# A change to a kernel

A Trainium2 kernel in Tile for eight cores. Each change is traced through the code before it is run; then its result is given, and at the end why.

## The inputs

From the reference program:

~~~python
D_MODEL = 1024
BATCH = 1
SEQ = 512
DEPTH = 2
GRID_W = 64
CTX_LEN = 256
N_MIXERS = 2
N_HEADS = 16
QK_NOPE_DIM = 64
QK_ROPE_DIM = 32
V_HEAD_DIM = 64
Q_LORA_RANK = 512
KV_LORA_RANK = 256
ROPE_THETA = 10000.0
Q_BLOCK = 128
CONV_WIDTH = 31
N_EXPERTS = 64
TOP_K = 6
N_GROUPS = 8
TOPK_GROUPS = 4
EXPERT_DIM = 256
SHARED_DIM = 256
ROUTED_SCALE = 2.5
EXPERT_BLOCK = 128
NORM_EPS = 1e-6
kernel_name = "hybrid_mla_conformer_moe_dit"
_drawn_inputs = setup_float32
def setup_float32(seed: int = 0) -> dict:
    key = jax.random.key(0)
    ks = iter(jax.random.split(key, 40))
    f32 = jnp.float32
    D = D_MODEL
    n_mla = (DEPTH + N_MIXERS - 1) // N_MIXERS
    n_conv = DEPTH // N_MIXERS
    def nrm(shape, scale):
        return jax.random.normal(next(ks), shape, f32) * scale
    def gain(shape):
        return 1.0 + nrm(shape, 0.1)
    return {
        "x": nrm((BATCH, SEQ, D), 1.0),
        "c": nrm((BATCH, D), 1.0),
        "ctx": nrm((BATCH, CTX_LEN, D), 1.0),
        "c_ctx": nrm((D,), 1.0),
        "mod_w": nrm((DEPTH, D, 6 * D), 0.5 * D ** -0.5),
        "mod_b": nrm((DEPTH, 6 * D), 0.02),
        "norm_mix_w": gain((DEPTH, D)),
        "norm_ffn_w": gain((DEPTH, D)),
        "mla_wq_a": nrm((n_mla, D, Q_LORA_RANK), D ** -0.5),
        "mla_q_norm": gain((n_mla, Q_LORA_RANK)),
        "mla_wq_b": nrm((n_mla, Q_LORA_RANK, N_HEADS * (QK_NOPE_DIM + QK_ROPE_DIM)), Q_LORA_RANK ** -0.5),
        "mla_wkv_a": nrm((n_mla, D, KV_LORA_RANK + QK_ROPE_DIM), D ** -0.5),
        "mla_kv_norm": gain((n_mla, KV_LORA_RANK)),
        "mla_wkv_b": nrm((n_mla, KV_LORA_RANK, N_HEADS * (QK_NOPE_DIM + V_HEAD_DIM)), KV_LORA_RANK ** -0.5),
        "mla_wo": nrm((n_mla, N_HEADS * V_HEAD_DIM, D), (N_HEADS * V_HEAD_DIM) ** -0.5),
        "conv_pw1_w": nrm((n_conv, D, 2 * D), D ** -0.5),
        "conv_pw1_b": nrm((n_conv, 2 * D), 0.02),
        "conv_dw_w": nrm((n_conv, CONV_WIDTH, D), CONV_WIDTH ** -0.5),
        "conv_dw_b": nrm((n_conv, D), 0.02),
        "conv_norm_w": gain((n_conv, D)),
        "conv_norm_b": nrm((n_conv, D), 0.02),
        "conv_pw2_w": nrm((n_conv, D, D), D ** -0.5),
        "conv_pw2_b": nrm((n_conv, D), 0.02),
        "router_w": nrm((DEPTH, D, N_EXPERTS), D ** -0.5),
        "router_bias": nrm((DEPTH, N_EXPERTS), 0.01),
        "exp_w1": nrm((DEPTH, N_EXPERTS, D, EXPERT_DIM), D ** -0.5),
        "exp_w3": nrm((DEPTH, N_EXPERTS, D, EXPERT_DIM), D ** -0.5),
        "exp_w2": nrm((DEPTH, N_EXPERTS, EXPERT_DIM, D), EXPERT_DIM ** -0.5),
        "shared_w1": nrm((DEPTH, D, SHARED_DIM), D ** -0.5),
        "shared_w3": nrm((DEPTH, D, SHARED_DIM), D ** -0.5),
        "shared_w2": nrm((DEPTH, SHARED_DIM, D), SHARED_DIM ** -0.5),
        "final_norm_w": gain((D,)),
    }
def setup_float32(seed=0):
    import zlib
    import numpy as np
    out = dict(_drawn_inputs(seed))
    spreads = {}
    factors = {'conv_pw1_b': 4.622, 'conv_dw_b': 3.816, 'conv_norm_b': 4.478, 'conv_pw2_b': 3.299}
    for name, (base, spread) in spreads.items():
        noise = np.random.default_rng([zlib.crc32(name.encode()), seed]).standard_normal(out[name].shape)
        drawn = base * np.exp(spread * noise) if base else spread * noise
        out[name] = __import__('jax').numpy.asarray(drawn.astype(out[name].dtype))
    for name, factor in factors.items():
        out[name] = (out[name] * factor).astype(out[name].dtype)
    return out
def setup_inputs():
    return {k: jnp.asarray(v).astype(jnp.bfloat16) for k, v in setup_float32(0).items()}
~~~

## The kernel

This version passes the check below. Parts that the changes do not touch are left out, as marked.

~~~python
import numpy as np
import ml_dtypes
from concourse import mybir
import concourse.bass as bass
ALL8 = ("core_a", "core_b", "hbm")
BF = mybir.dt.bfloat16
F32 = mybir.dt.float32
I32 = mybir.dt.int32
ACT = mybir.ActivationFunctionType
OP = mybir.AluOpType
AX = mybir.AxisListType
RG = [list(range(8))]
EPS = 1e-6
PT = 22
def input_shard_spec():
    return {
        "x": (None, ALL8, None),
        "ctx": (None, ALL8, None),
        "mod_w": (None, None, ALL8),
        "mod_b": (None, ALL8),
        "mla_wq_b": (None, None, ALL8),
        "mla_wkv_b": (None, None, ALL8),
        "exp_w1": (None, ALL8, None, None),
        "exp_w3": (None, ALL8, None, None),
        "exp_w2": (None, ALL8, None, None),
        "conv_dw_w": (None, None, ALL8),
        "conv_dw_b": (None, ALL8),
    }
def _consts():
    ident = np.eye(128, dtype=np.float32)
    sel = np.zeros((128, 4, 64), np.float32)
    for P in range(128):
# ... lines 33 to 35 left out
    col = np.tile(np.arange(64, dtype=np.float32), 8)
# ... lines 37 to 40 left out
    scale = 96.0 ** -0.5
# ... lines 42 to 48 left out
    iota = np.tile(np.arange(1, 129, dtype=np.float32), (128, 1))
    big = np.concatenate([ident, sel.reshape(128, 256), tri, iota, qtab, qtab2], axis=1)
    return big.astype(ml_dtypes.bfloat16)
def _ktab():
    row = np.repeat(np.arange(8, dtype=np.float32), 64)
    col = np.tile(np.arange(64, dtype=np.float32), 8)
    inv = (10000.0 ** (-np.arange(0, 16, 2, dtype=np.float32) / 16)).astype(np.float32)
    ar, ac = row[:, None] * inv, col[:, None] * inv
    ang = np.concatenate([ar, ar, ac, ac], axis=-1).astype(np.float32)
    sgn = np.where(np.arange(32) % 16 < 8, -1.0, 1.0).astype(np.float32)
    t = np.zeros((8, 96, 64), np.float32)
    t[:, 0:64, 0:32] = np.cos(ang).reshape(8, 64, 32)
    t[:, 0:64, 32:64] = (np.sin(ang) * sgn).reshape(8, 64, 32)
    t[:, 64:96, 0:32] = 1.0
    return t.reshape(768, 64)
def kernel(tc, ins, outs):
    nc = tc.nc
    from contextlib import ExitStack
    with ExitStack() as es:
        _body(tc, nc, ins, outs, es)
def _body(tc, nc, ins, outs, es):
    V, S, G, T, SP = nc.vector, nc.scalar, nc.gpsimd, nc.tensor, nc.sync
    perm = es.enter_context(tc.sbuf_pool(name="perm", bufs=1))
    cur = [perm]
    stack = []
    def phase(name):
        if stack:
            stack.pop().close()
        from contextlib import ExitStack
        e = ExitStack()
        cur[0] = e.enter_context(tc.sbuf_pool(name=name, bufs=1, reuse_waits="tile"))
        stack.append(e)
    wpool = es.enter_context(tc.sbuf_pool(name="wexp", bufs=6))
    pp = es.enter_context(tc.psum_pool(name="ps", bufs=4))
    def sb(shape, dt, name, tag=None, bufs=None, p=None):
        return (p or cur[0]).tile(list(shape), dt, name=name, tag=tag or name, bufs=bufs or 1)
    def big(name):
        return pp.tile([128, 1024], F32, name=name, tag="big", bufs=2)
    def mid(shape, dt, name):
        return pp.tile(list(shape), dt, name=name, tag="mid", bufs=4)
# ... lines 89 to 91 left out
    def after(dma, *ops):
        for op in ops:
            tc.add_manual_dep(dma.ins, op.ins.name,
                              mybir.DependencyInfo(mybir.DependencyClass.Sync, mybir.DependencyReason.DATA),
                              reason="load order")
        return dma
    def rows(ap1d):
        return ap1d.rearrange("(n c) -> n c", c=128)
    def rows2(ap2d):
        return ap2d.rearrange("l (n c) -> (l n) c", c=128)
# ... lines 102 to 117 left out
    modw = []
    for l in range(2):
        t = sb([128, 8, 768], BF, f"modw{l}", tag="modw", p=perm)
        modw.append(t)
    def load_modw(l, *gate):
        src = ins["mod_w"][l].rearrange("(k p) n -> p k n", p=128)
        for k in range(0, 8, 4):
            after(SP.dma_start(out=modw[l][:, k:k + 4, :], in_=src[:, k:k + 4, :]), *gate)
    load_modw(0)
    ident = kc[:, 0:128]
    sel = kc[:, 128:384].rearrange("p (q m) -> p q m", q=4)
    tri = kc[:, 384:512]
    iota1 = kc[:, 512:640]
# ... lines 131 to 136 left out
    wqb = sb([128, 4, 2, 128], BF, "wqb")
# ... lines 138 to 140 left out
    wo = sb([128, 8, 1024], BF, "wo", p=perm)
    def load_att(*gate):
        wqsrc = ins["mla_wq_b"][0].rearrange("(k p) (h n) -> p k h n", p=128, h=2)
        b1 = ins["conv_pw1_b"][0].rearrange("(s n) -> s n", s=2)
        for o, i_ in ((wqa[:], ins["mla_wq_a"][0].rearrange("(k p) n -> p k n", p=128)),
                      (ktl[:], kten[bass.ds(pid * 96, 96), :]),
                      *((wkvb[:, :, s_, h, :], ins["mla_wkv_b"][0].rearrange("(k p) (h s n) -> p k h s n", p=128, h=2, s=2)[:, :, h, s_, :])
                        for s_ in range(2) for h in range(2)),
                      (wqb[:, :, 0, 0:96], wqsrc[:, :, 0, :]),
                      (wqb[:, :, 1, 64:128], wqsrc[:, :, 1, 0:64]),
# ... lines 151 to 161 left out
    for l in range(2):
# ... lines 163 to 167 left out
        shw.append((w1, w3, w2)); rwt.append(rw); rbias.append(rb)
    def load_shared(l, *gate):
        w1, w3, w2 = shw[l]
        for o, i_ in ((w1[:], ins["shared_w1"][l].rearrange("(k p) n -> p k n", p=128)),
                      (w3[:], ins["shared_w3"][l].rearrange("(k p) n -> p k n", p=128)),
                      (w2[:], ins["shared_w2"][l].rearrange("(k p) n -> p k n", p=128))):
            after(SP.dma_start(out=o, in_=i_), *gate)
    def load_expert(l, e, *gate):
        w1 = wpool.tile([128, 8, 256], BF, name=f"ew1_{l}_{e}", tag="ew1")
        w3 = wpool.tile([128, 8, 256], BF, name=f"ew3_{l}_{e}", tag="ew3")
        w2 = wpool.tile([128, 2, 1024], BF, name=f"ew2_{l}_{e}", tag="ew2")
        for t, n in ((w1, "exp_w1"), (w3, "exp_w3"), (w2, "exp_w2")):
            after(SP.dma_start(out=t[:], in_=ins[n][l, e].rearrange("(k p) n -> p k n", p=128)), *gate)
        return w1, w3, w2
    identf = sb([128, 128], F32, "identf", p=perm)
    V.tensor_copy(identf[:], ident)
    negh = sb([128, 1], F32, "negh", p=perm)
    ones_f = sb([128, 1], F32, "ones_f", p=perm)
    G.memset(ones_f[:], 1.0)
    G.memset(negh[:], -0.5)
    ones_c = sb([128, 128], BF, "ones_c", p=perm)
    G.memset(ones_c[:], 1.0 / 1024)
    ones1 = sb([1, 64], BF, "ones1", p=perm)
    G.memset(ones1[:], 1.0)
    def rstd_of(ss, n, D, name):
        t = sb([n, 1], F32, name + "_t", tag="rs_t", bufs=2)
        V.tensor_scalar(t[:], ss, 1.0 / D, EPS, op0=OP.mult, op1=OP.add)
        r = sb([n, 1], F32, name + "_r", tag="rs_r", bufs=2)
        G.tensor_tensor(r[:], t[:], negh[0:n, :], op=OP.pow)
        return r
    def rms_rstd(src, n, D, name):
        junk = sb([n, D], BF, name + "_j", tag="junk")
        ss = sb([n, 1], F32, name + "_s", tag="rs_s", bufs=2)
        S.activation(junk[:], src, ACT.Square, accum_out=ss[:])
        return rstd_of(ss[:], n, D, name)
    def resid(half_ps, g, xprev, name):
        xn = sb([64, 1024], F32, name, tag="xs", bufs=2, p=perm)
        ssq = sb([64, 2], F32, name + "_q", tag="ssq", bufs=2, p=perm)
        junk = sb([64, 1024], BF, name + "_k", tag="junk")
        for n in range(2):
            o, c_ = half_ps(n), slice(n * 512, n * 512 + 512)
            V.tensor_tensor(xn[:, c_], o, g[:, c_], op=OP.mult)
            V.tensor_tensor(xn[:, c_], xn[:, c_], xprev[:, c_], op=OP.add)
            S.activation(junk[:, c_], xn[:, c_], ACT.Square, scale=1.0 / 32.0, accum_out=ssq[:, n:n + 1])
        return xn, ssq
    def rstd_ms(ssq, name):
        t = sb([64, 1], F32, name + "_t", tag="rs_t", bufs=2)
        V.tensor_scalar(t[:], ssq[:, 0:1], ssq[:, 1:2], EPS, op0=OP.add, op1=OP.add)
        r = sb([64, 1], F32, name + "_r", tag="rs_r", bufs=2)
        G.tensor_tensor(r[:], t[:], negh[0:64, :], op=OP.pow)
        return r
# ... lines 219 to 253 left out
    def mv(l, chunk, v=0):
        return mods[l][:, chunk * 8:(chunk + 1) * 8, v]
    def scale_of(l, chunk, wcol, name, v=0):
        t = sb([128, 8], F32, name, tag="sc", bufs=3, p=perm)
        V.scalar_tensor_tensor(t[:], mv(l, chunk, v), 1.0, vT[:, wcol:wcol + 8], op0=OP.add, op1=OP.mult)
        return t
    gates = {}
    def do_gate(l, i, *gate):
        gI = sb([128, 8, 128], BF, f"gI{l}{i}", tag="gI")
        after(G.tensor_tensor(gI[:], ident.unsqueeze(1).to_broadcast([128, 8, 128]),
                              mv(l, (2, 5)[i]).unsqueeze(2).to_broadcast([128, 8, 128]), op=OP.mult), *gate)
        g = sb([64, 1024], BF, f"gate{l}{i}", tag="gate", bufs=3, p=perm)
        for h in range(2):
            ps = mid([64, 512], F32, f"gps{l}{i}{h}")
            T.matmul(ps[:], ones64[:], gI[:, 4 * h:4 * h + 4, :], start=True, stop=True)
            S.activation(g[:, h * 512:(h + 1) * 512], ps[:], ACT.Copy)
        gates[l, i] = g
    def spin(out, rhs, n, *gate):
        m, w = out.shape[0], out.shape[1]
        for i in range(n):
            after(T.matmul(out, ident[:, 0:m], rhs[:, 0:w], start=True, stop=True), *(gate if i == 0 else ()))
# ... lines 275 to 284 left out
    hps = pp.tile([128, 8, 96], BF, name="hps", tag="big", bufs=2)
    for k in range(8):
        T.transpose(hps[:, k, :], xh[:, k * 128:(k + 1) * 128], ident[0:96, 0:96])
    s1x = scale_of(0, 1, 28, "s1x", 0)
    s1c = scale_of(0, 1, 28, "s1c", 1)
# ... lines 290 to 292 left out
    for (a, b, sc_, v) in ((0, 64, s1x, 0), (64, 96, s1c, 1)):
        n = b - a
        V.tensor_tensor(hTf[:, :, a:b], hps[:, :, a:b], sc_[:].unsqueeze(2).to_broadcast([128, 8, n]), op=OP.mult)
        V.tensor_tensor(hT[:, :, a:b], hTf[:, :, a:b], mv(0, 0, v).unsqueeze(2).to_broadcast([128, 8, n]), op=OP.add)
    load_modw(1, got_mod[0])
    for half in (0, 1):
        o, i_ = 8 * half, 8 * (1 - half)
        S.activation(wkva[:, :, 288:320].rearrange("p k (b n) -> p k b n", b=2)[:, :, :, o:o + 8],
                     wkva[:, :, 256:288].rearrange("p k (b n) -> p k b n", b=2)[:, :, :, i_:i_ + 8], ACT.Copy)
        for h, pe in ((0, 64), (1, 0)):
            G.tensor_copy(wqb[:, :, h, pe + 32:pe + 64].rearrange("p k (b n) -> p k b n", b=2)[:, :, :, o:o + 8],
                          wqb[:, :, h, pe:pe + 32].rearrange("p k (b n) -> p k b n", b=2)[:, :, :, i_:i_ + 8])
    kvps = mid([96, 320], F32, "kvps")
    spin(kvps[:], modw[0][:, 0, :], 12, got_mod[0])
    for k in range(8):
        got_kv = T.matmul(kvps[:], hT[:, k, :], wkva[:, k, :], start=(k == 0), stop=(k == 7))
    qps = mid([64, 512], F32, "qps")
    for k in range(8):
        after(T.matmul(qps[:], hT[:, k, 0:64], wqa[:, k, :], start=(k == 0), stop=(k == 7)), *([got_kv] if k == 0 else []))
    rkv = rms_rstd(kvps[:, 0:256], 96, 256, "nkv")
    rq = rms_rstd(qps[:], 64, 512, "nq")
    ckv = sb([96, 384], BF, "ckv")
    V.tensor_scalar(ckv[:, 0:256], kvps[:, 0:256], rkv[:], None, op0=OP.mult)
    kk = sb([96, 64], F32, "kk")
    V.tensor_tensor(kk[:], kvps[:, 256:320], ktl[:], op=OP.mult)
    V.tensor_tensor(ckv[:, 256:384].rearrange("p (d c) -> p d c", d=4), kk[:, 0:32].unsqueeze(1).to_broadcast([96, 4, 32]),
                    kk[:, 32:64].unsqueeze(1).to_broadcast([96, 4, 32]), op=OP.add)
    lat = sb([128, 544], BF, "lat")
    tps = mid([128, 3, 96], BF, "tps")
    for k in range(3):
        T.transpose(tps[:, k, :], ckv[:, k * 128:(k + 1) * 128], ident[0:96, 0:96])
    for k in range(2):
        V.tensor_scalar(lat[:, 256 + 96 * k:352 + 96 * k], tps[:, k, :], vT[:, 48 + k:49 + k], None, op0=OP.mult)
# ... lines 326 to 329 left out
    for k in range(4):
        T.transpose(tq[:, k, :], cq[:, k * 128:(k + 1) * 128], ident[0:64, 0:64])
    got_q = V.tensor_tensor(lat[:, 0:256].rearrange("p (k t) -> p k t", k=4), tq[:],
                    vT[:, 44:48].unsqueeze(2).to_broadcast([128, 4, 64]), op=OP.mult)
    latA = sb([128, 8, 544], BF, "latA")
    with tc.collective(replica_groups=RG, shared_outs=[latA[:]], sems=2) as cc:
        r1, r2 = cc.sems
        cc.remote_dma_broadcast_einops(latA[:, :, 256:544], lat[:, 256:544], remote_sem=r1, repeat="R p f -> S p R f")
        cc.remote_dma_broadcast_einops(latA[:, :, 0:256], lat[:, 0:256], remote_sem=r2, repeat="R p f -> S p R f")
        cc.wait_inc(r1, 16, acquire=[latA[:, :, 256:544]])
        cc.wait_inc(r2, 16, acquire=[latA[:, :, 0:256]])
    def ckvT(k):
        return latA[:, :, 256 + 96 * k:352 + 96 * k]
# ... lines 343 to 347 left out
        after(SP.dma_start(out=rwt[l][:], in_=ins["router_w"][l].rearrange("(k p) n -> p k n", p=128)), got_lat)
        after(SP.dma_start(out=rbias[l][:], in_=ins["router_bias"][l:l + 1, :].to_broadcast([64, 64])), got_lat)
    after(SP.dma_start(out=wo[:], in_=ins["mla_wo"][0].rearrange("(k p) n -> p k n", p=128)), got_lat)
# ... lines 351 to 354 left out
    for half in range(2):
# ... lines 356 to 385 left out
    O = sb([128, 4, 128], BF, "O")
    def scores(h, qi):
        sp = big(f"sp{h}{qi}")
        for half in range(2):
            T.matmul(sp[:, half * 512:half * 512 + 384], qT[h][:, qi * 128:(qi + 1) * 128],
                     kT[h][:, half * 384:(half + 1) * 384], start=True, stop=True)
        spv = sp[:].rearrange("p (a b) -> p a b", a=2)[:, :, 0:384]
        nm = sb([128, 1], F32, f"nm{h}{qi}", tag="nm", bufs=3)
        V.tensor_reduce(nm[:], spv, axis=AX.XY, op=OP.max, negate=True)
        P = sb([128, 768], BF, f"P{h}{qi}", tag="P", bufs=3)
        sm = sb([128, 1], F32, f"sm{h}{qi}", tag="sm", bufs=3)
        S.activation(P[:].rearrange("p (a b) -> p a b", a=2), spv, ACT.Exp, bias=nm[:], accum_out=sm[:])
        return P, sm
# ... lines 399 to 411 left out
    def do_bias(l):
        ps = mid([64, 64], F32, f"bps{l}")
        for k in range(8):
            T.matmul(ps[:], mv(l, 3)[:, k:k + 1].to_broadcast([128, 64]), rwf[l][:, k, :], start=(k == 0), stop=(k == 7))
        t = sb([64, 64], F32, f"bR{l}", p=perm)
        V.tensor_copy(t[:], ps[:])
        u_ = sb([64, 64], F32, f"rb5{l}", p=perm)
        V.tensor_scalar(u_[:], rbias[l][:], 0.5, None, op0=OP.add)
        return t, u_
# ... lines 421 to 442 left out
    for qi in range(4):
        T.transpose(ot[:, qi, :], O[:, qi, :], ident)
    oT = sb([128, 8, 64], BF, "oT")
    got_o = V.tensor_copy(oT[:].rearrange("p s t -> p (s t)"), ot[:].rearrange("p q t -> p (q t)"))
    aT = sb([128, 8, 64], BF, "aT")
    with tc.collective(replica_groups=RG, shared_outs=[aT[:]], sems=1) as cc:
        (r,) = cc.sems
        cc.remote_dma_broadcast_einops(aT[:], oT[:], remote_sem=r, rearrange="R p S f -> S p R f")
        cc.wait_inc(r, 16, acquire=[aT[:]])
    aps = big("aps")
    spin(aps[0:64, 0:512], wo[:, 0, :], 4, got_o)
    def wo_half(n):
        o = aps[0:64, n * 512:(n + 1) * 512]
        for k in range(8):
            T.matmul(o, aT[:, k, :], wo[:, k, n * 512:(n + 1) * 512], start=(k == 0), stop=(k == 7))
        return o
    got_att = V.tensor_copy(sb([1, 1], BF, "aflag")[:], aT[0:1, 0, 0:1])
    ex0 += [load_expert(0, e, got_att) for e in range(2, 5)]
    xq = resid(wo_half, gates[0, 0], xt[0:64, :], "xa0")
    phase("moe0")
    got_hi = [None]
    def norm_T(xs_, ssq, l, sccol_chunk, shchunk, wcol, name, router=None):
        ps = mid([128, 8, 64], F32, name + "_ps")
        for k in range(8):
            T.transpose(ps[:, k, :], xs_[:, k * 128:(k + 1) * 128], identf[0:64, 0:64])
        sc_ = scale_of(l, sccol_chunk, wcol, name + "_sc")
        rs = rstd_ms(ssq, name)
        hsc = sb([128, 8, 64], F32, name + "_hs", tag="hsc")
        V.tensor_tensor(hsc[:], ps[:], sc_[:].unsqueeze(2).to_broadcast([128, 8, 64]), op=OP.mult)
        extra = router(hsc, rs) if router is not None else None
        rp = mid([128, 64], F32, name + "_rp")
        T.matmul(rp[:], rs[:].to_broadcast([64, 128]), identf[0:64, 0:64], start=True, stop=True)
        h32 = sb([128, 8, 64], F32, name + "_h32", tag="h32")
        V.tensor_tensor(h32[:], hsc[:], rp[:].unsqueeze(1).to_broadcast([128, 8, 64]), op=OP.mult)
        hi = sb([128, 8, 64], BF, name + "_hi", tag="hhi", bufs=1)
        got_hi[0] = V.tensor_tensor(hi[:], h32[:], mv(l, shchunk).unsqueeze(2).to_broadcast([128, 8, 64]), op=OP.add)
        return hi, extra
    def moe(l, xq, experts, hook=None):
        xs_, ssq = xq
        bR, rb5 = rbs[l]
        def router(hsc, rs):
            lg = mid([64, 64], F32, f"lg{l}")
            for k in range(8):
                T.matmul(lg[:], hsc[:, k, :], rwf[l][:, k, :], start=(k == 0), stop=(k == 7))
            lx = sb([64, 64], F32, f"lx{l}", tag="lx")
            V.scalar_tensor_tensor(lx[:], lg[:], rs[:], bR[:], op0=OP.mult, op1=OP.add)
            th_ = sb([64, 64], F32, f"tanh{l}", tag="tanh")
            S.activation(th_[:], lx[:], ACT.Tanh, scale=0.5)
            return th_
# ... lines 492 to 523 left out
        wl = sb([128, 4, 8], F32, f"wl{l}", tag="wl")
        with tc.collective(replica_groups=RG, shared_outs=[hA[:], wl[:]], sems=2) as cc:
            r1, r2 = cc.sems
            cc.remote_dma_broadcast_einops(wl[:], wt[:], remote_sem=r2, rearrange="R (p q) (S e) -> S (R p) q e", sizes={"q": 4, "S": 8})
            cc.remote_dma_broadcast_einops(hA[:], ht[:], remote_sem=r1, repeat="R (p q) f -> S (R p) q f", sizes={"q": 4})
            cc.wait_inc(r2, 16, acquire=[wl[:]])
            cc.wait_inc(r1, 16, acquire=[hA[:]])
        w1, w3, w2 = shw[l]
        sha = mid([128, 4, 64], F32, f"sha{l}")
# ... lines 533 to 545 left out
        mb = sb([128, 4, 8], BF, f"mb{l}", tag="mb")
        V.tensor_scalar(mb[:], wl[:], 0.0, None, op0=OP.is_gt)
        psp = mid([128, 4, 8], F32, f"psp{l}")
        T.matmul(psp[:], tri, mb[:], start=True, stop=False)
        for d in (1, 2, 3):
            T.matmul(psp[:, d:4, :], ones_b[:], mb[:, 0:4 - d, :], start=False, stop=(d == 3))
        posm = sb([128, 4, 8], F32, f"posm{l}", tag="posm")
        V.scalar_tensor_tensor(posm[:], psp[:], 1.0, mb[:], op0=OP.add, op1=OP.mult)
        cnp = mid([128, 8], F32, f"cnp{l}")
        for q in range(4):
            T.matmul(cnp[:], ones_b[:], mb[:, q, :], start=(q == 0), stop=(q == 3))
        whl = sb([128, 4, 2, 8], BF, f"whl{l}", tag="whl")
        V.tensor_copy(whl[:, :, 0, :], wl[:])
        V.tensor_tensor(whl[:, :, 1, :], wl[:], whl[:, :, 0, :], op=OP.subtract)
        cnt = sb([128, 8], F32, f"cnt{l}", tag="cnt")
        V.tensor_copy(cnt[:], cnp[:])
        ncl = sb([1, 8], I32, f"ncl{l}", tag="ncl")
        V.tensor_scalar(ncl[:], cnt[0:1, :], 1.0, 128.0, op0=OP.max, op1=OP.min)
        exn = sb([128, 8], F32, f"exn{l}", tag="exn")
        G.tensor_scalar(exn[:], cnt[:], 128.0, 0.0, op0=OP.is_gt, op1=OP.add)
        ex_t = sb([128, 8], F32, f"ext{l}", tag="ext")
        for lim in (256.0, 384.0):
            G.tensor_scalar(ex_t[:], cnt[:], lim, 0.0, op0=OP.is_gt, op1=OP.add)
            G.tensor_tensor(exn[:], exn[:], ex_t[:], op=OP.add)
        inc = sb([128, 8], F32, f"inc{l}", tag="inc")
        G.tensor_copy(inc[:], exn[:])
        for i in range(1, 8):
            G.tensor_tensor(inc[:, i:i + 1], inc[:, i:i + 1], inc[:, i - 1:i], op=OP.add)
        exc = sb([128, 8], F32, f"exc{l}", tag="exc")
        G.tensor_tensor(exc[:], inc[:], exn[:], op=OP.subtract)
        def pick(uc, nm, *gate):
            fe = sb([128, 8], F32, f"fe{nm}", tag="fe", bufs=2)
            fb = sb([128, 8], F32, f"fb{nm}", tag="fb", bufs=2)
            after(V.tensor_scalar(fb[:], exc[:], uc, None, op0=OP.is_le), *gate)
            V.scalar_tensor_tensor(fe[:], inc[:], uc, fb[:], op0=OP.is_gt, op1=OP.mult)
            rr = sb([128, 8], F32, f"rr{nm}", tag="rr", bufs=2)
            off = sb([128, 1], F32, f"off{nm}", tag="off", bufs=2)
            V.tensor_scalar(rr[:], exc[:], uc, -1.0, op0=OP.subtract, op1=OP.add)
            V.scalar_tensor_tensor(rr[:], rr[:], -128.0, fe[:], op0=OP.mult, op1=OP.mult, accum_out=off[:])
            pe = sb([128, 4, 8], F32, f"pe{nm}", tag="pe", bufs=2)
            V.tensor_tensor(pe[:], posm[:], fe[:].unsqueeze(1).to_broadcast([128, 4, 8]), op=OP.mult)
            pu = sb([128, 4], F32, f"pu{nm}", tag="pu", bufs=2)
            V.tensor_reduce(pu[:], pe[:], axis=AX.X, op=OP.add)
            V.tensor_scalar(pu[:], pu[:], off[:], None, op0=OP.subtract)
            ei = sb([128, 1], F32, f"ei{nm}", tag="ei", bufs=2)
            V.scalar_tensor_tensor(rr[:], iota8[:], 1.0, fe[:], op0=OP.mult, op1=OP.mult, accum_out=ei[:])
            eii = sb([1, 1], I32, f"eii{nm}", tag="eii", bufs=2)
            V.tensor_copy(eii[:], ei[0:1, :])
            nu = sb([128, 1], F32, f"nu{nm}", tag="nu", bufs=2)
            V.scalar_tensor_tensor(rr[:], cnt[:], 1.0, fe[:], op0=OP.mult, op1=OP.mult, accum_out=nu[:])
            nui = sb([1, 1], I32, f"nui{nm}", tag="nui", bufs=2)
            V.tensor_scalar(nu[:], nu[:], off[:], None, op0=OP.subtract)
            V.tensor_scalar(nui[:], nu[0:1, :], 1.0, 128.0, op0=OP.max, op1=OP.min)
            return fe, pu, eii, nui
        def load_extra(eii, nm):
            ev = SP.value_load(eii[0:1, 0:1], min_val=0, max_val=7)
            a1 = wpool.tile([128, 8, 256], BF, name=f"xw1{nm}", tag="ew1")
            a3 = wpool.tile([128, 8, 256], BF, name=f"xw3{nm}", tag="ew3")
            a2 = wpool.tile([128, 2, 1024], BF, name=f"xw2{nm}", tag="ew2")
            for t, n in ((a1, "exp_w1"), (a3, "exp_w3"), (a2, "exp_w2")):
                SP.dma_start(out=t[:], in_=ins[n][l, bass.ds(ev, 1)].rearrange("o (k p) n -> p (o k) n", p=128))
            return a1, a3, a2
        def onehot(pcols, nm, bufs=5, gate=()):
            oh = sb([128, 4, 128], BF, f"oh{nm}", tag="oh", bufs=bufs)
            for q in range(4):
                after(V.tensor_scalar(oh[:, q, :], iota1, pcols(q), None, op0=OP.is_equal), *gate)
            return oh
        def slotw(oh, fe, nm):
            wp_ = mid([128, 2, 8], F32, f"wp{nm}")
            for q in range(4):
                T.matmul(wp_[:], oh[:, q, :], whl[:, q], start=(q == 0), stop=(q == 3))
            jk = sb([128, 2, 8], F32, f"jk{nm}", tag="jk", bufs=2)
            ws_ = sb([128, 1], F32, f"wsl{nm}", tag="wsl", bufs=3)
            if isinstance(fe, int):
                V.tensor_tensor(ws_[:], wp_[:, 0, fe:fe + 1], ones_f[:], op=OP.mult)
                V.tensor_tensor(ws_[:], ws_[:], wp_[:, 1, fe:fe + 1], op=OP.add)
            else:
                V.scalar_tensor_tensor(jk[:], wp_[:], 1.0, fe[:].unsqueeze(1).to_broadcast([128, 2, 8]),
                                       op0=OP.mult, op1=OP.mult, accum_out=ws_[:])
            return ws_
        def ohT_of(oh, nm, tag="ohT", bufs=9):
            tp = mid([128, 4, 128], BF, f"tp{nm}")
            for q in range(4):
                T.transpose(tp[:, q, :], oh[:, q, :], ident)
            o = sb([128, 4, 128], BF, f"ohT{nm}", tag=tag, bufs=bufs)
            S.copy(o[:], tp[:])
            return o
        def extent(ap, idx):
            regs = {}
            for key, eng in (("T", T), ("S", S), ("V", V)):
                n = eng.value_load(ap, min_val=1, max_val=128)
                r1, r4, r2 = (eng.shape_register(idx + i) for i in range(3))
                if key == "T":
                    eng.move_shape([r1], [[(1, n)]])
                else:
                    eng.move_shape([r4, r2], [[(1, n), (128, 4)], [(1, n), (128, 2)]])
                regs[key] = (r1, r4, r2)
            return regs
        def gather(oh, rg, nm):
            gp = big(f"gp{nm}")
            gv = gp[:].rearrange("p (k n) -> p k n", k=8)
            r1 = rg["T"][0]
            for k in range(8):
                for q in range(4):
                    T.matmul(gv[:, k, :].shape_from_register(r1), hA[:, q, k * 128:(k + 1) * 128],
                             oh[:, q, :].shape_from_register(r1), start=(q == 0), stop=(q == 3))
            xg = xgt[gather.i % 3]
            gather.i += 1
            g = V.tensor_copy(xg[:, 0:4, :].shape_from_register(rg["V"][1]), gv[:, 0:4, :].shape_from_register(rg["V"][1]))
            S.activation(xg[:, 4:8, :].shape_from_register(rg["S"][1]), gv[:, 4:8, :].shape_from_register(rg["S"][1]), ACT.Copy)
            return xg, g
        gather.i = 0
        def ffn1(xg, w, rg, nm):
            ab = mid([128, 4, 128], F32, f"ab{nm}")
            r1 = rg["T"][0]
            for s_ in range(2):
                for f in range(2):
                    for k in range(8):
                        T.matmul(ab[:, 2 * s_ + f, :].shape_from_register(r1), w[s_][:, k, f * 128:(f + 1) * 128],
                                 xg[:, k, :].shape_from_register(r1), start=(k == 0), stop=(k == 7))
            sa, sb_ = sat[ffn1.i % 2]
            ffn1.i += 1
            S.activation(sa[:].shape_from_register(rg["S"][2]), ab[:, 0:2, :].shape_from_register(rg["S"][2]), ACT.Silu)
            V.tensor_copy(sb_[:].shape_from_register(rg["V"][2]), ab[:, 2:4, :].shape_from_register(rg["V"][2]))
            hid = sb([128, 2, 128], BF, f"hid{nm}", tag="hid", bufs=2)
            ffn1.op = V.tensor_tensor(hid[:], sa[:], sb_[:], op=OP.mult)
            return hid
        ffn1.i = 0
        def ffn2(hid, w, sw, nm, tag="Y", ybufs=9):
            Y = sb([128, 1024], BF, f"Y{nm}", tag=tag, bufs=ybufs)
            for n in range(2):
                yb = mid([128, 512], F32, f"yb{nm}{n}")
                for f in range(2):
                    T.matmul(yb[:], hid[:, f, :], w[2][:, f, n * 512:(n + 1) * 512], start=(f == 0), stop=(f == 1))
                if n == 0:
                    S.activation(Y[:, 0:512], yb[:], ACT.Copy, scale=sw[:])
                else:
                    V.tensor_scalar(Y[:, 512:1024], yb[:], sw[:], None, op0=OP.mult)
            return Y
        uc = sb([128, 1], F32, f"uc{l}", tag="uc")
        G.memset(uc[:], 0.0)
        ohs, rgs, xgs = [], [], []
        nclx = sb([1, 9], I32, f"nclx{l}", tag="nclx")
        def begin(e):
            if e < 2:
                rgs.append(extent(ncl[0:1, e:e + 1], 3 * e))
            g = gather(ohs[e], rgs[e], f"{l}{e}")
            xgs.append(g[0])
            return g[1]
        def counts(e, gate):
            src = ncl[0:1, e:e + 1] if e < 8 else nui[0:1, 0:1]
            after(G.tensor_copy(nclx[0:1, e:e + 1], src), gate)
            rgs.append(extent(nclx[0:1, e:e + 1], 3 * e))
        def next_oh(e, *gate):
            if e < 8:
                ohs.append(onehot(lambda q, e=e: posm[:, q, e:e + 1], f"{l}{e}", gate=gate))
            elif e == 8:
                ohs.append(onehot(lambda q: pu[:, q:q + 1], f"{l}x"))
        next_oh(0)
        sp_ = mid([128, 512], F32, f"spin{l}")
        spin(sp_[:], shw[l][0][:].rearrange("p k n -> p (k n)"), 5, got_w)
        got_x = begin(0)
        next_oh(1)
        begin(1)
        next_oh(2, got_x)
        Ys, oTs = [], []
        exl = list(experts)
        for e in range(9):
            nm = f"{l}{e}"
            if e == 0 and len(exl) == 5:
                exl.append(load_expert(l, 5, got_x))
            if e + 6 < 8:
                exl.append(load_expert(l, e + 6))
            elif e + 6 == 8:
                exl.append(load_extra(eii, f"{l}x"))
            if hook is not None:
                hook(e, got_x)
            if e == 0:
                counts(2, got_x)
            hid = ffn1(xgs[e], exl[e], rgs[e], nm)
            if e == 1:
                fe, pu, eii, nui = pick(uc[:], f"{l}x", got_x)
                nx = sb([1, 1], I32, f"nx{l}", tag="nx")
                V.tensor_copy(nx[:], inc[0:1, 7:8])
            sw = slotw(ohs[e], e if e < 8 else fe, nm)
            oTs.append(ohT_of(ohs[e], nm))
            next_oh(e + 3, got_x)
            if e + 2 < 9:
                begin(e + 2)
            Ys.append(ffn2(hid, exl[e], sw, nm))
            if e + 3 < 9:
                counts(e + 3, ffn1.op)
        yp = sb([128, 8, 768], BF, f"yp{l}", tag="modw", p=perm)[:].rearrange("p a b -> p (a b)")[:, 0:4096] \
            .rearrange("p (q f) -> p q f", q=4)
        G.memset(yp, 0.0)
        nxv = nc.values_load(nx[0:1, 0:1], min_val=0, max_val=24)
        with tc.If(nxv > 1):
            with tc.For_i(1, nxv, 1):
                V.tensor_scalar(uc[:], uc[:], 1.0, None, op0=OP.add)
                fe2, pu2, eii2, nui2 = pick(uc[:], f"{l}o")
                xw2 = load_extra(eii2, f"{l}o")
                oh2 = onehot(lambda q: pu2[:, q:q + 1], f"{l}o")
                rg2 = extent(nui2[0:1, 0:1], 27)
                hid2 = ffn1(gather(oh2, rg2, f"{l}o")[0], xw2, rg2, f"{l}o")
                Y2 = ffn2(hid2, xw2, slotw(oh2, fe2, f"{l}o"), f"{l}o", "Yo", 1)
                oT2 = ohT_of(oh2, f"{l}o", "ohTo", 1)
                for n in range(2):
                    for q in range(4):
                        cb = mid([128, 512], F32, f"cbo{l}{q}{n}")
                        T.matmul(cb[:], oT2[:, q, :], Y2[:, n * 512:(n + 1) * 512], start=True, stop=True)
                        V.tensor_tensor(yp[:, q, n * 512:(n + 1) * 512], yp[:, q, n * 512:(n + 1) * 512], cb[:], op=OP.add)
        ys = big(f"ys{l}")
        yrs = []
        for n in range(2):
            for q in range(4):
                cb = mid([128, 512], F32, f"cb{l}{q}{n}")
                for u in range(9):
                    T.matmul(cb[:], oTs[u][:, q, :], Ys[u][:, n * 512:(n + 1) * 512], start=(u == 0), stop=(u == 8))
                V.tensor_tensor(yp[:, q, n * 512:(n + 1) * 512], yp[:, q, n * 512:(n + 1) * 512], cb[:], op=OP.add)
            if n == 0:
                yr2 = sb([128, 2, 4, 512], BF, f"yr{l}", tag="hA")
            yr = yr2[:, n]
            with tc.collective(replica_groups=RG, shared_outs=[yr], sems=1) as cc:
                (r,) = cc.sems
                cc.remote_dma_broadcast_einops(yr, yp[:, :, n * 512:(n + 1) * 512], remote_sem=r,
                                               rearrange="R (S p) q f -> S (R p) q f", sizes={"S": 8})
                cc.wait_inc(r, 16, acquire=[yr])
            yrs.append(yr)
        def ysum(n):
            o = ys[0:64, n * 512:(n + 1) * 512]
            for f in range(2):
                T.matmul(o, shh[:, f, :], w2[:, f, n * 512:(n + 1) * 512], start=(f == 0), stop=False)
            for q in range(4):
                T.matmul(o, sel[:, q, :], yrs[n][:, q, :], start=False, stop=(q == 3))
            return o
# ... lines 781 to 805 left out
    hi, _ = norm_T(*xq, 1, 1, 0, 36, "cv")
# ... lines 807 to 869 left out
    def pw2_half(n):
        o = ops_[0:64, n * 512:(n + 1) * 512]
        for k in range(8):
            T.matmul(o, sT[:, k, :], pw2[:, k, n * 512:(n + 1) * 512], start=(k == 0), stop=False)
        T.matmul(o, ones1[:], pw2b[:, n * 512:(n + 1) * 512], start=False, stop=True)
        return o
# ... lines 876 to 896 left out
~~~

## The check

Each version is built for the chip and then run in the instruction-level simulator with its race detector on. The run must end, and the outputs must be finite and agree with the reference within bounds. A version can fail by a data race, a semaphore race, a deadlock, NaN or inf, wrong values, a read of memory that it has not written, or a refusal by the build. The simulator fills memory that was never written with NaN and refuses most reads of bytes that still belong to an earlier tile. Tile gives a tile its slot at its first write; tiles of one tag take their slots in the order in which the code first writes them, while other ready work may be reordered; a deadlock over slots is found when the kernel is built.

## Change 1, to the kernel above

~~~diff
--- before.py
+++ after.py
@@ -12,6 +12,8 @@
 RG = [list(range(8))]
 EPS = 1e-6
 PT = 22
+NB = 5
+W = 128 * NB
 def input_shard_spec():
     return {
         "x": (None, ALL8, None),
@@ -189,11 +191,12 @@
     G.memset(ones_c[:], 1.0 / 1024)
     ones1 = sb([1, 64], BF, "ones1", p=perm)
     G.memset(ones1[:], 1.0)
+    rstd_last = [None]
     def rstd_of(ss, n, D, name):
         t = sb([n, 1], F32, name + "_t", tag="rs_t", bufs=2)
         V.tensor_scalar(t[:], ss, 1.0 / D, EPS, op0=OP.mult, op1=OP.add)
         r = sb([n, 1], F32, name + "_r", tag="rs_r", bufs=2)
-        G.tensor_tensor(r[:], t[:], negh[0:n, :], op=OP.pow)
+        rstd_last[0] = G.tensor_tensor(r[:], t[:], negh[0:n, :], op=OP.pow)
         return r
     def rms_rstd(src, n, D, name):
         junk = sb([n, D], BF, name + "_j", tag="junk")
@@ -299,9 +302,6 @@
         o, i_ = 8 * half, 8 * (1 - half)
         S.activation(wkva[:, :, 288:320].rearrange("p k (b n) -> p k b n", b=2)[:, :, :, o:o + 8],
                      wkva[:, :, 256:288].rearrange("p k (b n) -> p k b n", b=2)[:, :, :, i_:i_ + 8], ACT.Copy)
-        for h, pe in ((0, 64), (1, 0)):
-            G.tensor_copy(wqb[:, :, h, pe + 32:pe + 64].rearrange("p k (b n) -> p k b n", b=2)[:, :, :, o:o + 8],
-                          wqb[:, :, h, pe:pe + 32].rearrange("p k (b n) -> p k b n", b=2)[:, :, :, i_:i_ + 8])
     kvps = mid([96, 320], F32, "kvps")
     spin(kvps[:], modw[0][:, 0, :], 12, got_mod[0])
     for k in range(8):
@@ -311,6 +311,12 @@
         after(T.matmul(qps[:], hT[:, k, 0:64], wqa[:, k, :], start=(k == 0), stop=(k == 7)), *([got_kv] if k == 0 else []))
     rkv = rms_rstd(kvps[:, 0:256], 96, 256, "nkv")
     rq = rms_rstd(qps[:], 64, 512, "nq")
+    got_rq = rstd_last[0]
+    for half in (0, 1):
+        o, i_ = 8 * half, 8 * (1 - half)
+        for h, pe in ((0, 64), (1, 0)):
+            after(G.tensor_copy(wqb[:, :, h, pe + 32:pe + 64].rearrange("p k (b n) -> p k b n", b=2)[:, :, :, o:o + 8],
+                                wqb[:, :, h, pe:pe + 32].rearrange("p k (b n) -> p k b n", b=2)[:, :, :, i_:i_ + 8]), got_rq)
     ckv = sb([96, 384], BF, "ckv")
     V.tensor_scalar(ckv[:, 0:256], kvps[:, 0:256], rkv[:], None, op0=OP.mult)
     kk = sb([96, 64], F32, "kk")
@@ -460,6 +466,10 @@
     ex0 += [load_expert(0, e, got_att) for e in range(2, 5)]
     xq = resid(wo_half, gates[0, 0], xt[0:64, :], "xa0")
     phase("moe0")
+    yTP = sb([128, 8, W + 128], BF, "yTP", tag="modw", p=perm)
+    G.memset(yTP[:], 0.0)
+    p1 = sb([128, 1], F32, "p1", p=perm)
+    V.scalar_tensor_tensor(sb([128, 128], BF, "p1j")[:], ident, 1.0, iota1, op0=OP.mult, op1=OP.mult, accum_out=p1[:])
     got_hi = [None]
     def norm_T(xs_, ssq, l, sccol_chunk, shchunk, wcol, name, router=None):
         ps = mid([128, 8, 64], F32, name + "_ps")
@@ -554,17 +564,36 @@
         cnp = mid([128, 8], F32, f"cnp{l}")
         for q in range(4):
             T.matmul(cnp[:], ones_b[:], mb[:, q, :], start=(q == 0), stop=(q == 3))
-        whl = sb([128, 4, 2, 8], BF, f"whl{l}", tag="whl")
-        V.tensor_copy(whl[:, :, 0, :], wl[:])
-        V.tensor_tensor(whl[:, :, 1, :], wl[:], whl[:, :, 0, :], op=OP.subtract)
+        mw = sb([128, 4, 6, 8], BF, f"mw{l}", tag="mw")
+        G.memset(mw[:], 0.0)
+        for q in range(4):
+            G.tensor_copy(mw[:, q, q, :], p1[:].to_broadcast([128, 8]))
+        V.tensor_copy(mw[:, :, 4, :], wl[:])
+        V.tensor_tensor(mw[:, :, 5, :], wl[:], mw[:, :, 4, :], op=OP.subtract)
+        metaP = sb([6, W + 128], F32, f"metaP{l}", tag="metaP")
+        G.memset(metaP[:], 0.0)
         cnt = sb([128, 8], F32, f"cnt{l}", tag="cnt")
         V.tensor_copy(cnt[:], cnp[:])
-        ncl = sb([1, 8], I32, f"ncl{l}", tag="ncl")
-        V.tensor_scalar(ncl[:], cnt[0:1, :], 1.0, 128.0, op0=OP.max, op1=OP.min)
+        ncl = sb([1, 2], I32, f"ncl{l}", tag="ncl")
+        V.tensor_scalar(ncl[:], cnt[0:1, 0:2], 1.0, 128.0, op0=OP.max, op1=OP.min)
+        m1 = sb([128, 8], F32, f"m1{l}", tag="m1")
+        G.tensor_scalar(m1[:], cnt[:], 128.0, 0.0, op0=OP.min, op1=OP.add)
+        om = sb([128, 8], F32, f"om{l}", tag="om")
+        G.tensor_copy(om[:], m1[:])
+        for i in range(1, 8):
+            G.tensor_tensor(om[:, i:i + 1], om[:, i:i + 1], om[:, i - 1:i], op=OP.add)
+        fit = sb([128, 8], F32, f"fit{l}", tag="fit")
+        G.tensor_scalar(fit[:], om[:], float(W), 0.0, op0=OP.is_le, op1=OP.add)
+        ncf = sb([1, 8, 2], F32, f"ncf{l}", tag="ncf")
+        G.tensor_tensor(ncf[:, :, 0], m1[0:1, :], fit[0:1, :], op=OP.mult)
+        G.tensor_tensor(ncf[:, :, 1], om[0:1, :], m1[0:1, :], op=OP.subtract)
+        nco = sb([1, 8, 2], I32, f"nco{l}", tag="nco")
+        G.tensor_scalar(nco[:, :, 0], ncf[:, :, 0], 1.0, 128.0, op0=OP.max, op1=OP.min)
+        G.tensor_scalar(nco[:, :, 1], ncf[:, :, 1], float(W), 0.0, op0=OP.min, op1=OP.add)
         exn = sb([128, 8], F32, f"exn{l}", tag="exn")
-        G.tensor_scalar(exn[:], cnt[:], 128.0, 0.0, op0=OP.is_gt, op1=OP.add)
+        G.tensor_scalar(exn[:], fit[:], -1.0, 1.0, op0=OP.mult, op1=OP.add)
         ex_t = sb([128, 8], F32, f"ext{l}", tag="ext")
-        for lim in (256.0, 384.0):
+        for lim in (128.0, 256.0, 384.0):
             G.tensor_scalar(ex_t[:], cnt[:], lim, 0.0, op0=OP.is_gt, op1=OP.add)
             G.tensor_tensor(exn[:], exn[:], ex_t[:], op=OP.add)
         inc = sb([128, 8], F32, f"inc{l}", tag="inc")
@@ -573,6 +602,8 @@
             G.tensor_tensor(inc[:, i:i + 1], inc[:, i:i + 1], inc[:, i - 1:i], op=OP.add)
         exc = sb([128, 8], F32, f"exc{l}", tag="exc")
         G.tensor_tensor(exc[:], inc[:], exn[:], op=OP.subtract)
+        exf = sb([128, 8], F32, f"exf{l}", tag="exf")
+        G.tensor_tensor(exf[:], exc[:], fit[:], op=OP.subtract)
         def pick(uc, nm, *gate):
             fe = sb([128, 8], F32, f"fe{nm}", tag="fe", bufs=2)
             fb = sb([128, 8], F32, f"fb{nm}", tag="fb", bufs=2)
@@ -580,7 +611,7 @@
             V.scalar_tensor_tensor(fe[:], inc[:], uc, fb[:], op0=OP.is_gt, op1=OP.mult)
             rr = sb([128, 8], F32, f"rr{nm}", tag="rr", bufs=2)
             off = sb([128, 1], F32, f"off{nm}", tag="off", bufs=2)
-            V.tensor_scalar(rr[:], exc[:], uc, -1.0, op0=OP.subtract, op1=OP.add)
+            V.tensor_scalar(rr[:], exf[:], uc, None, op0=OP.subtract)
             V.scalar_tensor_tensor(rr[:], rr[:], -128.0, fe[:], op0=OP.mult, op1=OP.mult, accum_out=off[:])
             pe = sb([128, 4, 8], F32, f"pe{nm}", tag="pe", bufs=2)
             V.tensor_tensor(pe[:], posm[:], fe[:].unsqueeze(1).to_broadcast([128, 4, 8]), op=OP.mult)
@@ -596,7 +627,7 @@
             nui = sb([1, 1], I32, f"nui{nm}", tag="nui", bufs=2)
             V.tensor_scalar(nu[:], nu[:], off[:], None, op0=OP.subtract)
             V.tensor_scalar(nui[:], nu[0:1, :], 1.0, 128.0, op0=OP.max, op1=OP.min)
-            return fe, pu, eii, nui
+            return fe, pu, eii, nui, nu
         def load_extra(eii, nm):
             ev = SP.value_load(eii[0:1, 0:1], min_val=0, max_val=7)
             a1 = wpool.tile([128, 8, 256], BF, name=f"xw1{nm}", tag="ew1")
@@ -613,15 +644,11 @@
         def slotw(oh, fe, nm):
             wp_ = mid([128, 2, 8], F32, f"wp{nm}")
             for q in range(4):
-                T.matmul(wp_[:], oh[:, q, :], whl[:, q], start=(q == 0), stop=(q == 3))
+                T.matmul(wp_[:], oh[:, q, :], mw[:, q, 4:6, :], start=(q == 0), stop=(q == 3))
             jk = sb([128, 2, 8], F32, f"jk{nm}", tag="jk", bufs=2)
             ws_ = sb([128, 1], F32, f"wsl{nm}", tag="wsl", bufs=3)
-            if isinstance(fe, int):
-                V.tensor_tensor(ws_[:], wp_[:, 0, fe:fe + 1], ones_f[:], op=OP.mult)
-                V.tensor_tensor(ws_[:], ws_[:], wp_[:, 1, fe:fe + 1], op=OP.add)
-            else:
-                V.scalar_tensor_tensor(jk[:], wp_[:], 1.0, fe[:].unsqueeze(1).to_broadcast([128, 2, 8]),
-                                       op0=OP.mult, op1=OP.mult, accum_out=ws_[:])
+            V.scalar_tensor_tensor(jk[:], wp_[:], 1.0, fe[:].unsqueeze(1).to_broadcast([128, 2, 8]),
+                                   op0=OP.mult, op1=OP.mult, accum_out=ws_[:])
             return ws_
         def ohT_of(oh, nm, tag="ohT", bufs=9):
             tp = mid([128, 4, 128], BF, f"tp{nm}")
@@ -634,12 +661,12 @@
             regs = {}
             for key, eng in (("T", T), ("S", S), ("V", V)):
                 n = eng.value_load(ap, min_val=1, max_val=128)
-                r1, r4, r2 = (eng.shape_register(idx + i) for i in range(3))
+                ra, r4, r2 = (eng.shape_register(idx + i) for i in range(3))
                 if key == "T":
-                    eng.move_shape([r1], [[(1, n)]])
+                    eng.move_shape([ra], [[(1, n)]])
                 else:
                     eng.move_shape([r4, r2], [[(1, n), (128, 4)], [(1, n), (128, 2)]])
-                regs[key] = (r1, r4, r2)
+                regs[key] = (ra, r4, r2)
             return regs
         def gather(oh, rg, nm):
             gp = big(f"gp{nm}")
@@ -682,10 +709,20 @@
                 else:
                     V.tensor_scalar(Y[:, 512:1024], yb[:], sw[:], None, op0=OP.mult)
             return Y
-        uc = sb([128, 1], F32, f"uc{l}", tag="uc")
-        G.memset(uc[:], 0.0)
-        ohs, rgs, xgs = [], [], []
-        nclx = sb([1, 9], I32, f"nclx{l}", tag="nclx")
+        def ffn2t(hid, w, rg, off, nm):
+            yq = big(f"yq{nm}")
+            yv = yq[:].rearrange("p (c n) -> p c n", c=8)
+            r1 = rg["T"][0]
+            for c in range(8):
+                for f in range(2):
+                    T.matmul(yv[:, c, :].shape_from_register(r1), w[2][:, f, c * 128:(c + 1) * 128],
+                             hid[:, f, :].shape_from_register(r1), start=(f == 0), stop=(f == 1))
+            V.tensor_copy(yTP[:, 0:4, bass.ds(off["V"], 128)], yv[:, 0:4, :])
+            S.activation(yTP[:, 4:8, bass.ds(off["S"], 128)], yv[:, 4:8, :], ACT.Copy)
+        uc0 = sb([128, 1], F32, f"uc0{l}", tag="uc0")
+        G.memset(uc0[:], 0.0)
+        ohs, rgs, xgs, offs = [], [], [], []
+        nclx = sb([1, 18], I32, f"nclx{l}", tag="nclx")
         def begin(e):
             if e < 2:
                 rgs.append(extent(ncl[0:1, e:e + 1], 3 * e))
@@ -693,9 +730,29 @@
             xgs.append(g[0])
             return g[1]
         def counts(e, gate):
-            src = ncl[0:1, e:e + 1] if e < 8 else nui[0:1, 0:1]
-            after(G.tensor_copy(nclx[0:1, e:e + 1], src), gate)
-            rgs.append(extent(nclx[0:1, e:e + 1], 3 * e))
+            src = nco[0:1, e, :] if e < 8 else nui8[0:1, :]
+            after(G.tensor_copy(nclx[0:1, 2 * e:2 * e + 2], src), gate)
+            if e >= 2:
+                rgs.append(extent(nclx[0:1, 2 * e:2 * e + 1], 3 * e))
+            ap = nclx[0:1, 2 * e + 1:2 * e + 2]
+            offs.append({k: eng.value_load(ap, min_val=0, max_val=W) for k, eng in (("S", S), ("V", V))})
+        def meta(e):
+            mt = mid([6, 128], F32, f"mt{l}{e}")
+            for q in range(4):
+                T.matmul(mt[:], mw[:, q, :, e] if e < 8 else mwx[:, q, :], ohs[e][:, q, :], start=(q == 0), stop=(q == 3))
+            S.copy(metaP[:, bass.ds(offs[e]["S"], 128)], mt[:])
+        ohP, wP = [], []
+        def packed_oh(b):
+            pm = mid([128, 6], F32, f"pm{l}{b}")
+            T.transpose(pm[:], metaP[:, b * 128:(b + 1) * 128], identf[0:6, 0:6])
+            pq = sb([128, 6], F32, f"pq{l}{b}", tag="pq", bufs=NB)
+            V.tensor_copy(pq[:], pm[:])
+            w_ = sb([128, 1], F32, f"wP{l}{b}", tag="wP", bufs=NB)
+            V.tensor_tensor(w_[:], pq[:, 4:5], pq[:, 5:6], op=OP.add)
+            o = sb([128, 4, 128], BF, f"ohP{l}{b}", tag="ohP", bufs=NB)
+            for q in range(4):
+                V.tensor_scalar(o[:, q, :], iota1, pq[:, q:q + 1], None, op0=OP.is_equal)
+            ohP.append(o); wP.append(w_)
         def next_oh(e, *gate):
             if e < 8:
                 ohs.append(onehot(lambda q, e=e: posm[:, q, e:e + 1], f"{l}{e}", gate=gate))
@@ -708,7 +765,6 @@
         next_oh(1)
         begin(1)
         next_oh(2, got_x)
-        Ys, oTs = [], []
         exl = list(experts)
         for e in range(9):
             nm = f"{l}{e}"
@@ -721,28 +777,51 @@
             if hook is not None:
                 hook(e, got_x)
             if e == 0:
-                counts(2, got_x)
+                for i in range(3):
+                    counts(i, got_x)
             hid = ffn1(xgs[e], exl[e], rgs[e], nm)
+            if e == 0:
+                meta(0)
+                meta(1)
             if e == 1:
-                fe, pu, eii, nui = pick(uc[:], f"{l}x", got_x)
+                fe, pu, eii, _, nu = pick(uc0[:], f"{l}x", got_x)
+                tot = sb([128, 2], F32, f"tot{l}", tag="tot")
+                G.tensor_scalar(tot[:, 0:1], nu[:], 128.0, om[:, 7:8], op0=OP.min, op1=OP.add)
+                G.tensor_scalar(tot[:, 1:2], tot[:, 0:1], float(W), 0.0, op0=OP.is_le, op1=OP.add)
+                nui8 = sb([1, 2], I32, f"nui8{l}", tag="nui8")
+                n8 = sb([1, 1], F32, f"n8{l}", tag="n8")
+                G.tensor_tensor(n8[:], nu[0:1, :], tot[0:1, 1:2], op=OP.mult)
+                G.tensor_scalar(nui8[:, 0:1], n8[:], 1.0, 128.0, op0=OP.max, op1=OP.min)
+                G.tensor_scalar(nui8[:, 1:2], om[0:1, 7:8], float(W), 0.0, op0=OP.min, op1=OP.add)
+                nxf = sb([1, 1], F32, f"nxf{l}", tag="nxf")
+                G.tensor_tensor(nxf[:], inc[0:1, 7:8], tot[0:1, 1:2], op=OP.subtract)
                 nx = sb([1, 1], I32, f"nx{l}", tag="nx")
-                V.tensor_copy(nx[:], inc[0:1, 7:8])
-            sw = slotw(ohs[e], e if e < 8 else fe, nm)
-            oTs.append(ohT_of(ohs[e], nm))
+                G.tensor_scalar(nx[:], nxf[:], 0.0, 32.0, op0=OP.max, op1=OP.min)
+                uc = sb([128, 1], F32, f"uc{l}", tag="uc")
+                G.tensor_scalar(uc[:], tot[:, 1:2], -1.0, 0.0, op0=OP.add, op1=OP.add)
+                mwt = sb([128, 4, 6, 8], BF, f"mwt{l}", tag="mwt")
+                G.tensor_tensor(mwt[:].rearrange("p q k e -> p (q k) e"), mw[:].rearrange("p q k e -> p (q k) e"),
+                                fe[:].unsqueeze(1).to_broadcast([128, 24, 8]), op=OP.mult)
+                mwf = sb([128, 4, 6], F32, f"mwf{l}", tag="mwf")
+                V.tensor_reduce(mwf[:], mwt[:], axis=AX.X, op=OP.add)
+                mwx = sb([128, 4, 6], BF, f"mwx{l}", tag="mwx")
+                V.tensor_copy(mwx[:], mwf[:])
             next_oh(e + 3, got_x)
             if e + 2 < 9:
                 begin(e + 2)
-            Ys.append(ffn2(hid, exl[e], sw, nm))
+                meta(e + 2)
+            ffn2t(hid, exl[e], rgs[e], offs[e], nm)
             if e + 3 < 9:
                 counts(e + 3, ffn1.op)
-        yp = sb([128, 8, 768], BF, f"yp{l}", tag="modw", p=perm)[:].rearrange("p a b -> p (a b)")[:, 0:4096] \
-            .rearrange("p (q f) -> p q f", q=4)
+            for b in {7: (0, 1, 2), 8: (3, 4)}.get(e, ()):
+                packed_oh(b)
+        yp = sb([128, 4, 1024], BF, f"yp{l}", tag="yp")[:]
         G.memset(yp, 0.0)
-        nxv = nc.values_load(nx[0:1, 0:1], min_val=0, max_val=24)
-        with tc.If(nxv > 1):
-            with tc.For_i(1, nxv, 1):
+        nxv = nc.values_load(nx[0:1, 0:1], min_val=0, max_val=32)
+        with tc.If(nxv > 0):
+            with tc.For_i(0, nxv, 1):
                 V.tensor_scalar(uc[:], uc[:], 1.0, None, op0=OP.add)
-                fe2, pu2, eii2, nui2 = pick(uc[:], f"{l}o")
+                fe2, pu2, eii2, nui2, _ = pick(uc[:], f"{l}o")
                 xw2 = load_extra(eii2, f"{l}o")
                 oh2 = onehot(lambda q: pu2[:, q:q + 1], f"{l}o")
                 rg2 = extent(nui2[0:1, 0:1], 27)
@@ -754,13 +833,22 @@
                         cb = mid([128, 512], F32, f"cbo{l}{q}{n}")
                         T.matmul(cb[:], oT2[:, q, :], Y2[:, n * 512:(n + 1) * 512], start=True, stop=True)
                         V.tensor_tensor(yp[:, q, n * 512:(n + 1) * 512], yp[:, q, n * 512:(n + 1) * 512], cb[:], op=OP.add)
+        Ys = []
+        for b in range(NB):
+            yt = mid([128, 8, 128], BF, f"yt{l}{b}")
+            for c in range(8):
+                T.transpose(yt[:, c, :], yTP[:, c, b * 128:(b + 1) * 128], ident)
+            Y = sb([128, 8, 128], BF, f"Y{l}{b}", tag="Y", bufs=NB)
+            S.activation(Y[:, 0:4, :], yt[:, 0:4, :], ACT.Copy, scale=wP[b][:])
+            V.tensor_scalar(Y[:, 4:8, :], yt[:, 4:8, :], wP[b][:], None, op0=OP.mult)
+            Ys.append(Y[:].rearrange("p c n -> p (c n)"))
         ys = big(f"ys{l}")
         yrs = []
         for n in range(2):
             for q in range(4):
                 cb = mid([128, 512], F32, f"cb{l}{q}{n}")
-                for u in range(9):
-                    T.matmul(cb[:], oTs[u][:, q, :], Ys[u][:, n * 512:(n + 1) * 512], start=(u == 0), stop=(u == 8))
+                for u in range(NB):
+                    T.matmul(cb[:], ohP[u][:, q, :], Ys[u][:, n * 512:(n + 1) * 512], start=(u == 0), stop=(u == NB - 1))
                 V.tensor_tensor(yp[:, q, n * 512:(n + 1) * 512], yp[:, q, n * 512:(n + 1) * 512], cb[:], op=OP.add)
             if n == 0:
                 yr2 = sb([128, 2, 4, 512], BF, f"yr{l}", tag="hA")
~~~

### Trace

1. Hunks in order.
 - Constants `NB = 5`, `W = 640`.
 - `rstd_of` records its G `pow` op in `rstd_last`.
 - The four `wqb` rotary copies on G move after `rq`, gated on `got_rq`.
 - After `phase("moe0")`: `yTP` [128,8,768] BF in perm, tag `modw`, zeroed once; `p1` and `p1j`.
 - `whl` becomes `mw` [128,4,6,8]; `metaP` [6,768] F32 is new; `ncl` shrinks to 2; `m1`, `om`, `fit`, `ncf`, `nco` and `exf` are new; `exn` is recomputed.
 - `pick` uses `exf` and returns `nu`; `slotw` reads `mw[:, q, 4:6, :]`; `extent` renames a local.
 - `ffn2t` is new: tag `big` tile `yq`, written into `yTP` at a register offset.
 - `counts`, `meta`, `packed_oh`: tag `mid` PSUM tiles, rings `pq`, `wP`, `ohP` of 5.
 - The loop replaces `slotw`/`ohT_of`/`ffn2` with `meta`/`ffn2t`; `yp` moves to the phase pool; the overflow loop starts at 0.
 - Combine: five transposed blocks `Y` with `ohP` in place of nine pairs.

2. Moved `wqb` copies. `got_rq` is the `pow` of `rq`, because `rms_rstd` for `rq` runs last before `got_rq = rstd_last[0]`. That `pow` depends on `qps`, which reads `hT` and `wqa`, not `wqb`. No cycle follows. The copied column sets are unchanged, and both operands are SBUF, as G requires.

3. `yTP` in tag `modw`. The bytes are 8 × 768 × 2 = 12288, equal to `modw`. The slot is shared with `modw1`, so the memset must follow the last read of `modw1`. Could this cycle? `do_mod` and `hook0` are partly left out, so the position of those reads is not visible. The existing line `spin(kvps[:], modw[0][:, 0, :], 12, got_mod[0])` follows `load_modw(1, ...)` in code, so a reader written after the next tile's load is tolerated when it can run. No printed line closes a cycle; this stays an unverified risk.

4. Space in the phase pool. `yp` adds 8192 bytes, `metaP` 3072, the `mw`/`mwt` pair 768, and small tiles around 1 KiB. `Y` falls from 9 to 5 tiles of 2048 (minus 8192), and `ohT` 9 × 1024 becomes `ohP` 5 × 1024 (minus 4096); `whl` also leaves. Growth is below 1 KiB. PSUM keeps 2 × 2 banks for `big` plus 4 for `mid`, eight in all.

5. Metadata. `p1` accumulates `ident * iota1`, which is p+1, exact in bf16 to 128. `mw[:, q, q, :]` holds p+1 and rows 4 and 5 hold high and low weight. `mt` = six rows by 128 slots, from 4 accumulating matmuls over q, with lhsT [128,6] and a step of 8 elements. All 128 columns of `mt` are written since `ohs[e][:, q, :]` is used at its full width. `S.copy(metaP[:, bass.ds(offs[e]["S"], 128)], mt[:])` therefore reads only written bytes. Unused slots give zeros.

6. Offsets, by hand with counts 48, 50, 40: `om` = 48, 98, 138 and offsets 0, 48, 98. Expert 0 fills columns 0..127, expert 1 overwrites 48..175, expert 2 overwrites 98..225. The write order follows e on S, with overlapping ranges. The last offset is capped at 640, and 640 + 128 = 768, which is the width. No index leaves the tile.

7. Overflow arithmetic. If an expert fits and has 200 tokens, `exn` = 0 + 1 and `off` = -128 × (0 - 1 - 0) = 128, so its second block is picked. If it does not fit, `exf` = `exc` and `off` = 0. `uc` starts at 0 when the extra fits and at -1 when not; the loop adds 1 first. With no extras `nxf` = 0 - 1, clipped to 0, and the loop is skipped. These agree.

8. A non-fitting expert. Take `om` - `m1` = 600, `m1` = 60: `fit` = 0, yet `meta` still writes its unmasked weights at 600..659. Columns 600..639 lie in block 4, while the overflow loop also adds that expert. That would count it partly twice. It needs more than 640 slots on a core. The mean is 512 × 6 / 8 = 384, so with these inputs the case is possible but not shown.

9. `ffn2t`. The producer is `T.matmul(yv[:, c, :].shape_from_register(r1), ..., hid[:, f, :].shape_from_register(r1), ...)`. `move_shape([ra], [[(1, n)]])` gives n columns, n being the expert's count clamped to 1..128. For a mean of 48, the written columns in each 128-wide block c are 0..47.
 The consumers are `V.tensor_copy(yTP[:, 0:4, bass.ds(off["V"], 128)], yv[:, 0:4, :])` and the S copy of `yv[:, 4:8, :]`. Neither uses a shape register; both read columns 0..127. Does anything write columns 48..127 of `yq`? `big` only creates the tile, and no memset precedes the matmuls. For `f` = 0 and 1 both matmuls use the same `r1`. Nothing writes them.

10. Is the partial read excused by what lies there? `yq0` takes one of two `big` slots, after `gp` tiles whose matmuls also wrote n columns only. Columns 48..127 in each block then belong to an older tile, or to none. The Trainium skill's PSUM page says `first_mm` clears bits and not data, and that bytes a matmul does not write keep their old content. So `start=True` does not initialise them. The check refuses most reads of an earlier tile's bytes and fills never-written bytes with NaN.
 The older code avoids this: `gather` reads `gv` through `rg["V"][1]` and `rg["S"][1]`, `ffn1` reads `ab` through `rg["V"][2]` and `rg["S"][2]`, and the full-width product reads the separate `sat` buffers, not a fresh PSUM tile.

11. Would later stages hide it if the read were allowed? Expert 1's block overwrites columns 48..175, so most of the excess is replaced. The tail after the last expert is not. `wP` is 0 there, which kills finite leftovers but not NaN: 0 × NaN stays NaN in `Y`. Scores write 0..383 and 512..895 of a `big` tile, so blocks 3 and 7 may have held nothing on some partitions. Masking downstream therefore does not make the read legal.

12. Combine and layer 1. `yt` [128,8,128] BF is 2048 bytes, one bank; transposes there do not accumulate. `packed_oh` for b = 0..2 at e = 7 reads columns 0..383 of `metaP` before `meta` could be complete? `meta(8)` was issued at e = 6 (`begin(e + 2)`), so all nine precede it. At e = 7 `packed_oh` follows them. `yTP` is not rezeroed for layer 1, but its leftovers are finite under zero weight, and `metaP` is rezeroed.

13. Ranking. The full-width read of a partly written `yq` occurs at expert 0 of layer 0 whenever its count is under 128, on any schedule. The step 8 fault depends on load, and the `modw` slot question depends on unseen lines. If the simulator let the stale bytes through, NaN would be the next danger and a pass would need finite leftovers. The forecast is a refused read of another tile's or unwritten PSUM bytes in `ffn2t`.

Verdict before the run: it reads memory that it has not written, or goes out of bounds (chance of passing: 22 in 100).

### Result

The version read memory that it had not written, or went out of bounds.

~~~text
concourse.bass_interp.WorkerFailure: Worker process crashed during simulation: 1 (exit code 1), 2 (exit code 1), 3 (exit code 1), 4 (exit code 1), 5 (exit code 1), 6 (exit code 1), 7 (exit code 1), 8 (exit code 1)
Worker 1 raised RuntimeError: Attempt to read data for psum tensor yq00_1445 (id: 60) accessed memory that's potentially conflicting with
- sp12_686 (line 88, id: 35)
- aps_777 (line 88, id: 44)
- gp01_1193 (line 88, 
~~~

## Trying a fix

Steps 9 and 10 found it: `yq00_1445` (id 60) is expert 0's `yq` of layer 0, read past the register's columns. `sp12_686` (id 35), `aps_777` (id 44) and `gp01_1193`, where the message is cut, are earlier `big` tiles whose bytes lie there.

~~~diff
--- before.py
+++ after.py
@@ -713,9 +713,8 @@
             yq = big(f"yq{nm}")
             yv = yq[:].rearrange("p (c n) -> p c n", c=8)
-            r1 = rg["T"][0]
             for c in range(8):
                 for f in range(2):
-                    T.matmul(yv[:, c, :].shape_from_register(r1), w[2][:, f, c * 128:(c + 1) * 128],
-                             hid[:, f, :].shape_from_register(r1), start=(f == 0), stop=(f == 1))
+                    T.matmul(yv[:, c, :], w[2][:, f, c * 128:(c + 1) * 128],
+                             hid[:, f, :], start=(f == 0), stop=(f == 1))
             V.tensor_copy(yTP[:, 0:4, bass.ds(off["V"], 128)], yv[:, 0:4, :])
             S.activation(yTP[:, 4:8, bass.ds(off["S"], 128)], yv[:, 4:8, :], ACT.Copy)
~~~

Full-width matmuls write all 1024 columns of `yq` before either copy. `hid` is written at width 128, and the old `ffn2` already read it whole, so its excess columns are likely finite. Later experts overwrite them, and the tail has weight 0. No space is added. The remaining risks are the unmasked metadata of an expert or extra that does not fit in 640 slots, and a fault in the dynamic offsets that this stop hid. Chance of passing: 73 in 100.

The patched version passed the check.

The pass confirms that the full-width matmuls end the refused read, and the patch cures the fault. It gives up the count-narrowed second matmul, leaving the narrowed gather and first matmuls. That the excess columns of `hid` are finite rests on the left-out lines of `sat`. Experts or extras that do not fit in 640 slots keep unmasked weights in `meta`, still to be mended. The patched version was not run on a chip.

## Why change 1 failed

The deciding rule, in the check's text, is that most reads of bytes that still belong to an earlier tile are refused. The Trainium skill's PSUM page adds that `first_mm` clears bits and not data. Before the change, `ffn2` wrote each `yb` at full width before reading it.

On a chip (not run), excess columns are overwritten by the next expert or weighted by 0, so finite leftovers vanish. A NaN in a column no tile ever filled would survive; the printed lines do not exclude that, so harm is unclear.

The trace in hindsight. The forecast was right. Step 9 decided it, and step 10 supplied the older tiles. Step 3 rested on left-out lines; the patched version keeps `yTP` in tag `modw` and passes, so no slot deadlock exists there, and the space is enough, as step 4 reckoned. Step 8 stays open: the patched version still has that fault, since the repair touches only the matmuls. In its example the non-fitting expert has its count clamped to 1, so only slot 600 holds its own token and is counted twice; slots 601..639 carry weights on foreign values. The ninth, extra block has the same gap when it does not fit. The pass does not test either unless some core needs over 640 slots, which was not shown.

To carry over. When a matmul output is narrowed by a shape register, check that no reader of that PSUM tile takes more columns than were written, or that the remaining columns it reads are written first. Zero weights or later overwrites downstream do not make the earlier read legal.
